# A change to a kernel

A Trainium2 kernel in Tile for eight cores. Each change is traced through the code before it is run; then its result is given, and at the end why.

## The inputs

From the reference program:

~~~python
D_MODEL = 1024
BATCH = 1
SEQ = 512
DEPTH = 1
DEC_BATCH = 1
DEC_SEQ = 512
PAST_LEN = 128
D_POOL = 512
POOL_WINDOWS = (2, 4, 8, 16)
N_POOL_GROUPS = len(POOL_WINDOWS)
POOL_GROUP = D_POOL // N_POOL_GROUPS
D_HYENA = 512
HYENA_ORDER = 2
SHORT_CONV = 3
FILTER_EMB = 33
FILTER_HIDDEN = 64
DECAY_TARGET = 1e-2
FAST_DECAY_PCT = 0.3
SLOW_DECAY_PCT = 1.5
N_BRANCH = 2
D_IN = D_POOL + (HYENA_ORDER + 1) * D_HYENA + N_BRANCH * D_MODEL
PEER_HEADS = 8
PEER_NKEYS = 128
PEER_EXPERTS = PEER_NKEYS * PEER_NKEYS
PEER_DQ = 256
PEER_DHALF = PEER_DQ // 2
PEER_TOPK = 16
TOKEN_BLOCK = 128
EPS = 1e-6
kernel_name = "pool_hyena_peer_gated_encoder"
_drawn_inputs = setup_float32
def setup_float32(seed: int = 0) -> dict:
    key = jax.random.key(0)
    ks = jax.random.split(key, 26)
    f32 = jnp.float32
    nrm = lambda k, shape, scale: jax.random.normal(k, shape, f32) * scale
    L_ = DEPTH
    return {
        "x_prompt": nrm(ks[0], (BATCH, SEQ, D_MODEL), 1.0),
        "x_sample": nrm(ks[1], (DEC_BATCH, DEC_SEQ, D_MODEL), 1.0),
        "norm1_g": 1.0 + nrm(ks[2], (L_, D_MODEL), 0.05),
        "w_in": nrm(ks[3], (L_, D_MODEL, D_IN), D_MODEL ** -0.5),
        "pool_w": nrm(ks[4], (L_, N_POOL_GROUPS, POOL_GROUP, POOL_GROUP), POOL_GROUP ** -0.5),
        "pool_scale": 1.0 + nrm(ks[5], (L_, D_POOL), 0.1),
        "conv_w": nrm(ks[6], (L_, SHORT_CONV, (HYENA_ORDER + 1) * D_HYENA), SHORT_CONV ** -0.5),
        "conv_b": nrm(ks[7], (L_, (HYENA_ORDER + 1) * D_HYENA), 0.01),
        "filt_w1": nrm(ks[8], (L_, FILTER_EMB, FILTER_HIDDEN), FILTER_EMB ** -0.5),
        "filt_b1": nrm(ks[9], (L_, FILTER_HIDDEN), 0.1),
        "filt_f1": 1.0 + nrm(ks[10], (L_, FILTER_HIDDEN), 0.1),
        "filt_w2": nrm(ks[11], (L_, FILTER_HIDDEN, FILTER_HIDDEN), FILTER_HIDDEN ** -0.5),
        "filt_b2": nrm(ks[12], (L_, FILTER_HIDDEN), 0.1),
        "filt_f2": 1.0 + nrm(ks[13], (L_, FILTER_HIDDEN), 0.1),
        "filt_w3": nrm(ks[14], (L_, FILTER_HIDDEN, 2 * D_HYENA), 0.04 * FILTER_HIDDEN ** -0.5),
        "hyena_bias": nrm(ks[15], (L_, D_HYENA), 1.0),
        "w_pool_out": nrm(ks[16], (L_, D_POOL, D_MODEL), D_POOL ** -0.5),
        "w_hyena_out": nrm(ks[17], (L_, D_HYENA, D_MODEL), D_HYENA ** -0.5),
        "w_o": nrm(ks[18], (L_, D_MODEL, D_MODEL), D_MODEL ** -0.5),
        "norm2_g": 1.0 + nrm(ks[19], (L_, D_MODEL), 0.05),
        "peer_wq": nrm(ks[20], (L_, D_MODEL, PEER_HEADS * PEER_DQ), D_MODEL ** -0.5),
        "peer_keys": nrm(ks[21], (L_, PEER_HEADS, 2, PEER_NKEYS, PEER_DHALF), PEER_DHALF ** -0.5),
        "peer_u": nrm(ks[22], (L_, PEER_EXPERTS, D_MODEL), D_MODEL ** -0.5),
        "peer_v": nrm(ks[23], (L_, PEER_EXPERTS, D_MODEL), PEER_TOPK ** -0.5),
        "normf_g": 1.0 + nrm(ks[24], (D_MODEL,), 0.05),
    }
def setup_float32(seed=0):
    import zlib
    import numpy as np
    out = dict(_drawn_inputs(seed))
    spreads = {}
    factors = {'conv_b': 4.427, 'filt_b1': 3.514, 'filt_f1': 5.539, 'filt_b2': 3.551, 'filt_f2': 6.09}
    for name, (base, spread) in spreads.items():
        noise = np.random.default_rng([zlib.crc32(name.encode()), seed]).standard_normal(out[name].shape)
        drawn = base * np.exp(spread * noise) if base else spread * noise
        out[name] = __import__('jax').numpy.asarray(drawn.astype(out[name].dtype))
    for name, factor in factors.items():
        out[name] = (out[name] * factor).astype(out[name].dtype)
    return out
def setup_inputs():
    return {k: jnp.asarray(v).astype(jnp.bfloat16) for k, v in setup_float32(0).items()}
~~~

## The kernel

This version passes the check below. Parts that the changes do not touch are left out, as marked.

~~~python
import math
from contextlib import ExitStack
import ml_dtypes
import numpy as np
import concourse.tile as tile
from concourse import bass, mybir
BF = mybir.dt.bfloat16
F32 = mybir.dt.float32
I32 = mybir.dt.int32
OP = mybir.AluOpType
ACT = mybir.ActivationFunctionType
AX = mybir.AxisListType
GROUP = [list(range(8))]
EPS = 1e-6
DBG = []
def input_shard_spec():
    return {}
def _tables():
    bf = ml_dtypes.bfloat16
    n = np.arange(512)
    ang = np.pi * np.outer(2 * n + 1, 2 * n + 1) / 2048.0
    c4, s4 = np.cos(ang), np.sin(ang)
# ... lines 23 to 45 left out
    return dict(
# ... lines 47 to 52 left out
        iota=np.tile(np.arange(128), (128, 1)).astype(bf),
        iotai=np.tile(np.arange(128), (128, 1)).astype(np.int32),
        selg=np.stack([np.arange(128)[None, :] == 64 + 16 * np.arange(2)[:, None] + p // 8 for p in range(128)]).astype(bf),
        sel=np.stack([np.arange(240) == 112 + p % 16 for p in range(128)]).astype(bf),
    )
def kernel(tc, ins, outs):
    nc = tc.nc
    with ExitStack() as es:
        _body(tc, nc, ins, outs, es)
def _body(tc, nc, ins, outs, es):
    T = {k: nc.inline_tensor(np.ascontiguousarray(v), name="tab_" + k) for k, v in _tables().items()}
    pool = lambda n: es.enter_context(tc.sbuf_pool(name=n, bufs=1))
    misc = pool("misc")
    RA, RB, RC, RE, RF, RP, RU, RM = (pool(n) for n in ("ra", "rb", "rc", "re", "rf", "rp", "ru", "rm"))
    class Bump:
        def __init__(self, p, start=0):
            self.p, self.at = p, start
        def tile(self, shape, dt, name):
            n = int(np.prod(shape[1:])) * (2 if dt == BF else 4)
            t = self.p.tile(shape, dt, name=name, offset=self.at)
            self.at += -(-n // 32) * 32
            return t
# ... lines 75 to 77 left out
    def mm(shape=(128, 512), tag="mm"):
        return psum.tile(list(shape), F32, name=tag, tag=tag, bufs=2)
    def tp(shape=(128, 8, 128)):
        return psum.tile(list(shape), BF, name="tp", tag="tp", bufs=2)
    def dump(name, ap, dt=F32):
        if name in DBG:
            d = nc.dram_tensor(name, list(ap.shape), dt)
            nc.gpsimd.dma_start(out=d[:], in_=ap)
    V = nc.vector
    A = nc.scalar
    PE = nc.tensor
    SP = nc.sync
    ET = mybir.EngineType
    G = nc.gpsimd
    ident = misc.tile([128, 128], BF, name="ident")
    x = RP.tile([128, 4, 1024], BF, name="x", offset=0)
    xT = RP.tile([128, 8, 512], BF, name="xT", offset=8192)
    w4 = RP.tile([128, 8, 4, 128], BF, name="w4", offset=16384)
    cs = RP.tile([128, 2, 4, 512], BF, name="cs", offset=24576)
    Rr = RE.tile([128, 512], F32, name="Rr", offset=14336)
    Dg = RE.tile([128, 4, 128], F32, name="Dg", offset=16384)
    xg = RE.tile([128, 4, 1024], BF, name="xg", offset=18432)
    wg = RE.tile([128, 8, 512], BF, name="wg", offset=26624)
    g1r = RA.tile([128, 1024], BF, name="g1r", offset=8192)
    g2r = RA.tile([128, 1024], BF, name="g2r", offset=10240)
    mctx = ExitStack()
    mctx.enter_context(tc.manual_schedule(engines={ET.PE, ET.Activation, ET.DVE, ET.SP}))
    epst = misc.tile([128, 1], F32, name="epst")
    V.memset(epst[:], EPS)
    wrm = misc.tile([128, 1], F32, name="wrm")
    A.activation(wrm[:], epst[:], ACT.Sin)
    pid2 = A.partition_id()
    wb = C0.tile([128, 128], BF, "wb")
    V.memset(wb[:], 0.0)
    ones = C0.tile([128, 128], F32, "ones")
    V.memset(ones[:], 1.0)
    vr = C0.tile([13, 128], BF, "vr")
    vf = C0.tile([4, 64], BF, "vf")
    zf = RF.tile([33, 2, 512], BF, name="zf", offset=4096)
    fw1 = C0.tile([33, 64], BF, "fw1")
    fw2 = C0.tile([64, 64], BF, "fw2")
    fw3 = C0.tile([64, 3, 128], BF, "fw3")
    SP.dma_start(out=ident[:], in_=T["eye"][:])
    SP.dma_start(out=g1r[:], in_=ins["norm1_g"][0:1, :].to_broadcast([128, 1024]))
    pid = SP.partition_id()
# ... lines 123 to 129 left out
    def load_w4(j, eng=SP, gg=g):
        eng.dma_start(out=w4[:, :, j], in_=w4v[:, :, j, bass.ds(gg, 1), :].rearrange("p k a c -> p k (a c)"))
    for k, nm in enumerate(("filt_f1", "filt_b1", "filt_f2", "filt_b2")):
        A.dma_start(out=vf[k:k + 1], in_=ins[nm][:, :])
    A.dma_start(out=fw1[:], in_=ins["filt_w1"][0])
    load_w4(3, A, g2)
    load_w4(2)
    SP.dma_start(out=zf[:], in_=T["z"][:].rearrange("(b e) t -> e b t", b=2))
    SP.dma_start(out=vr[0:9], in_=ins["conv_w"][0].rearrange("k (j g c) -> (k j) g c", g=4, c=128)[:, bass.ds(g, 1), :].rearrange("j g c -> j (g c)"))
    SP.dma_start(out=vr[9:12], in_=ins["conv_b"][0].rearrange("(j g c) -> j g c", g=4, c=128)[:, bass.ds(g, 1), :].rearrange("j g c -> j (g c)"))
    SP.dma_start(out=vr[12:13], in_=ins["pool_scale"][0].rearrange("(g c) -> g c", c=128)[bass.ds(g, 1), :])
    load_w4(1)
    SP.dma_start(out=fw2[:], in_=ins["filt_w2"][0])
    load_w4(0)
    for ab in range(2):
        SP.dma_start(out=cs[:, ab], in_=T["cs"][:, ab])
    SP.dma_start(out=fw3[:, 0:2], in_=ins["filt_w3"][0].rearrange("h (a g c) -> h a g c", a=2, g=4)[:, :, bass.ds(g, 1), :].rearrange("h a g c -> h a (g c)"))
    dec = RF.tile([128, 4, 128], BF, name="dec", offset=6144)
    SP.dma_start(out=dec[:], in_=T["dec"][bass.ds(g, 1)].rearrange("g p a c -> p (g a) c"))
    ks = RB.tile([128, 2, 4, 512], BF, name="ks", offset=16384)
    for ab in range(2):
        SP.dma_start(out=ks[:, ab], in_=T["ks"][:, ab])
    biasr = C0.tile([128, 128], BF, "biasr")
    SP.dma_start(out=biasr[:], in_=ins["hyena_bias"][0].rearrange("(g c) -> g c", c=128)[bass.ds(g, 1), :].to_broadcast([128, 128]))
    SP.dma_start(out=wg[:], in_=ins["w_in"][0, :, 2048:4096].rearrange("(k p) (g c) -> p k g c", p=128, g=4)[:, :, bass.ds(g, 1), :].rearrange("p k g c -> p k (g c)"))
    band = RF.tile([128, 4, 144], BF, name="band", offset=0)
    SP.dma_start(out=band[:], in_=T["band"][bass.ds(g, 1)].rearrange("g p a c -> p (g a) c"))
    pw = RC.tile([128, 128], BF, name="pw", offset=24576 + 6144)
    SP.dma_start(out=pw[:], in_=ins["pool_w"][0, bass.ds(g, 1)].rearrange("g c d -> (g c) d"))
    xo = misc.tile([128, 1024], BF, name="xo")
    wpo = RB.tile([128, 4, 1024], BF, name="wpo", offset=0)
    who = RB.tile([128, 4, 1024], BF, name="who", offset=8192)
    wo = RB.tile([128, 8, 1024], BF, name="wo", offset=16384)
    keys = RP.tile([128, 16, 128], BF, name="keys", offset=16384)
    SP.dma_start(out=wpo[:], in_=ins["w_pool_out"][0].rearrange("(k p) n -> p k n", p=128))
    SP.dma_start(out=who[:], in_=ins["w_hyena_out"][0].rearrange("(k p) n -> p k n", p=128))
    SP.dma_start(out=keys[:], in_=ins["peer_keys"][0].rearrange("h p (a k) c -> (h p a) k c", k=16))
    SP.dma_start(out=xo[0:64], in_=ins["x_prompt"][0, bass.ds(pid * 64, 64), :])
    SP.dma_start(out=xo[64:128], in_=ins["x_sample"][0, bass.ds(pid * 64, 64), :])
    SP.dma_start(out=g2r[:], in_=ins["norm2_g"][0:1, :].to_broadcast([128, 1024]))
    scratch = nc.dram_tensor("scratch", [4, 8], BF)
    def sp_after(i, ap):
        SP.dma_start(out=scratch[i:i + 1, 0:4], in_=ap)
    ust = {}
    UST = [(RP, 0), (RP, 4096), (RA, 12288), (RU, 0), (RU, 4096), (RP, 0), (RP, 4096), (RA, 12288)]
    def load_u(pr):
        p_, off = UST[pr]
        ust[pr] = u = p_.tile([128, 2, 1024], BF, name=f"ust{pr}", offset=off)
        SP.dma_start(out=u[:], in_=ins["peer_u"][0, bass.ds(pid * 2048 + pr * 256, 256)].rearrange("(i j) d -> j i d", i=2))
    UT = [None] * 16
    def ut_pe(i, tag="tp"):
        p = psum.tile([128, 8, 128], BF, name=tag, tag=tag, bufs=2)
        for k in range(8):
            PE.transpose(p[:, k], ust[i // 2][:, i % 2, k * 128:(k + 1) * 128], ident[:])
        return p
    def ut_ev(i, p, eng):
        UT[i] = RE.tile([128, 8, 128], BF, name=f"ut{i}", offset=i * 2048)
        (A.copy if eng is A else V.tensor_copy)(UT[i][:], p[:])
    mhalf = misc.tile([128, 1], F32, name="mhalf")
    V.memset(mhalf[:], -0.5)
    def rsqrt(out, a, b, r=slice(None)):
        G.tensor_tensor(out, a, b, OP.add)
        G.tensor_tensor(out, out, mhalf[r], OP.pow)
    def ut_block(i, eng):
        ut_ev(i, ut_pe(i), eng)
    def warm(n, t=None):
        p = mm((128, 4, 128))
        for b in range(n):
            PE.matmul(p[:, b % 4], lhsT=(t or wb)[:], rhs=(t or wb)[:], start=True, stop=True)
    ss = misc.tile([128, 4], F32, name="ss")
    rs = misc.tile([128, 4], F32, name="rs")
    def square(tt):
        junk = misc.tile([128, 8, 128], BF, name="junk", tag="junk")
        A.activation(junk[:].rearrange("p a b -> p (a b)"), x[:, tt], ACT.Square, scale=1.0 / 32, accum_out=ss[:, tt:tt + 1])
    def x_T(tt):
        p = tp() if tt < 2 else psum.tile([128, 8, 128], BF, name="mg", tag="mg", bufs=2)
        for k in range(8):
            PE.transpose(p[:, k], xg[:, tt, k * 128:(k + 1) * 128], ident[:])
        (V.tensor_copy if tt % 2 else A.copy)(xT[:, :, tt * 128:(tt + 1) * 128], p[:])
# ... lines 209 to 223 left out
    PU = [C0.tile([128, 514], BF, f"u{j}") for j in range(3)]
# ... lines 225 to 227 left out
    dg = C0.tile([128, 9, 128], BF, "dg")
    kpm = C0.tile([128, 4, 2, 128], BF, "kpm")
    Kr = C0.tile([128, 4, 128], BF, "Kr")
    Ki = C0.tile([128, 4, 128], BF, "Ki")
    bias5 = C0.tile([128, 128], F32, "bias5")
    fc = C0.tile([64, 4], F32, "fc")
    fcol = C0.tile([64, 4], F32, "fcol")
    FT = Bump(RC, C0.at)
    snd = RC.tile([128, 2, 8, 64], BF, name="snd", offset=24576)
    sgs = RC.tile([128, 4, 8, 64], BF, name="sgs", offset=24576 + 2048)
    E0, E1 = Bump(RE, 18432), Bump(RE, 10240)
    cv, pp = {}, {}
    def proj_mm(j, ks=range(8)):
        if 0 in ks:
            pp[j] = mm(tag="mm" if j == 0 else "mu")
        for k in ks:
            PE.matmul(pp[j][:], lhsT=w4[:, k, 1 + j], rhs=xT[:, k], start=(k == 0), stop=(k == 7))
    def proj_ev(j):
        V.tensor_tensor(PU[j][:, 1:513], pp[j][:], Rr[:], OP.mult)
    def conv(j):
        p = mm(tag="mg" if j == 1 else "mm")
        for k in range(3):
            PE.matmul(p[:], lhsT=dg[:, 3 * k + j], rhs=PU[j][:, k:k + 512], start=(k == 0), stop=(k == 2))
        cv[j] = p
    def row_scale(tt):
        rsqrt(rs[:, tt:tt + 1], ss[:, tt:tt + 1], epst[:])
        V.tensor_scalar(Dg[:, tt], ident[:], rs[:, tt:tt + 1], None, OP.mult)
# ... lines 255 to 265 left out
    MAG = float(1.5 * 2 ** 23)
    hc = [FT.tile([64, 512], BF, n) for n in ("hhi", "hlo", "fh2")]
    fu = FT.tile([64, 512], F32, "fu")
    frnd = FT.tile([64, 512], F32, "frnd")
    pf = {}
    def filt_mm(li):
        pf[li] = p = mm(tag="mg")
        if li == 0:
            for b in range(2):
                PE.matmul(p[0:64], lhsT=fw1[:], rhs=zf[:, b], start=(b == 0), stop=(b == 1))
        else:
            PE.matmul(p[0:64], lhsT=fw2[:], rhs=hc[0][:], start=True, stop=False)
            PE.matmul(p[0:64], lhsT=fw2[:], rhs=hc[1][:], start=False, stop=True)
    def filt_u(li):
        V.tensor_scalar(fu[:], pf[li][0:64], fcol[:, 2 * li:2 * li + 1], fcol[:, 2 * li + 1:2 * li + 2], OP.mult, OP.add)
    def filt_r(li):
        V.tensor_scalar(frnd[:], fu[:], MAG, -MAG, OP.add, OP.add)
        V.tensor_tensor(fu[:], fu[:], frnd[:], OP.subtract)
# ... lines 284 to 286 left out
    col = misc.tile([128, 13], F32, name="col")
# ... lines 288 to 298 left out
    xn = RP.tile([128, 8, 512], BF, name="xn", offset=0)
# ... lines 300 to 311 left out
    vb = E0.tile([128, 512], BF, "vb")
    zz = E0.tile([128, 512], BF, "zz")
    x0 = E0.tile([128, 512], BF, "x0")
    zt = E0.tile([128, 4, 128], BF, "zt")
# ... lines 316 to 333 left out
    for ab in range(2):
# ... lines 335 to 338 left out
        zb = E0.tile([128, 4, 128], BF, f"zb{ab}")
# ... lines 340 to 354 left out
    av = E1.tile([128, 4, 128], BF, "av")
    def spec(ft):
        pa = mm((128, 2, 128), tag="mg")
        for ab in range(2):
            for tt in range(4):
                PE.matmul(pa[:, ab], lhsT=ks[:, ab, tt, ft * 128:(ft + 1) * 128], rhs=kpm[:, tt, ab], start=(tt == 0), stop=(tt == 3))
        V.scalar_tensor_tensor(Kr[:, ft], pa[:, 0], 1.0 / 512, bias5[:], OP.mult, OP.add)
        V.tensor_scalar(Ki[:, ft], pa[:, 1], 1.0 / 512, None, OP.mult)
# ... lines 363 to 365 left out
    Yr = E0.tile([128, 4, 128], BF, "Yr")
    Yn = E0.tile([128, 4, 128], BF, "Yn")
    yt = E1.tile([128, 2, 4, 128], BF, "yt")
    pld = E1.tile([128, 512], BF, "pld")
    rcv = [M0.tile([128, 8, 64], BF, name=f"rcv{b}") for b in range(2)]
    sgr = M0.tile([128, 4, 8, 64], BF, name="sgr")
    kT = misc.tile([128, 16, 8, 16], BF, name="kT")
    def key_pe(hf, tag):
        p = psum.tile([128, 8, 128], BF, name=tag, tag=tag, bufs=2)
        for k in range(8):
            PE.transpose(p[:, k], keys[:, hf * 8 + k], ident[:])
        return p
    def key_ev(hf, p):
        A.copy(kT[:, :, :, hf * 8:hf * 8 + 8], p[:].rearrange("p k (l a) -> p l a k", a=8))
    with tc.collective(replica_groups=GROUP, shared_outs=[rcv[0][:], rcv[1][:], sgr[:]], sems=6) as cc:
        s = cc.sems
        def gate(b):
            p = mm(tag="mu")
            for k in range(8):
                PE.matmul(p[:], lhsT=wg[:, k, b * 128:(b + 1) * 128], rhs=xn[:, k], start=(k == 0), stop=(k == 7))
            A.activation(sgs[:, b].rearrange("p s t -> p (s t)"), p[:], ACT.Sigmoid)
            inc = cc.remote_dma_broadcast_einops(sgr[:, b], sgs[:, b], remote_sem=s[b], rearrange="R p S f -> S p R f")
            cc.wait_inc(s[b], inc, acquire=[sgr[:, b]])
# ... lines 389 to 416 left out
        wq = [RC.tile([128, 8, 512], BF, name=f"wq{c}", offset=c * 8192) for c in range(3)]
        def load_wq(c):
            SP.dma_start(out=wq[c][:], in_=ins["peer_wq"][0, :, c * 512:(c + 1) * 512].rearrange("(k p) n -> p k n", p=128))
# ... lines 420 to 433 left out
    xa = [RF.tile([128, 8, 8, 64 - 32 * b], BF, name=f"xa{b}", offset=b * 8192) for b in range(2)]
    xctx = ExitStack()
    xcc = xctx.enter_context(tc.collective(replica_groups=GROUP, shared_outs=[t[:] for t in xa], sems=2))
    wq.append(RC.tile([128, 8, 512], BF, name="wq3", offset=24576))
    load_wq(3)
    mT = M0.tile([128, 8, 128], BF, name="mT")
    sgv = sgr[:].rearrange("p b (s g) t -> p g b s t", s=2)
    mx, px = {}, {}
    for b, w in ((0, wpo), (1, who)):
        for hf in range(2):
            px[hf, b] = p = mm((128, 4, 128), tag=("mm", "mu")[b])
            mx[hf, b] = RA.tile([128, 4, 128], BF, name=f"mxt{hf}{b}", offset=2048 + (hf * 2 + b) * 1024)
# ... lines 446 to 450 left out
    def mul(hf, b, d0, d1):
        V.tensor_tensor(mx[hf, b][:, d0:d1].rearrange("p b (s t) -> p b s t", s=2),
                        px[hf, b][:, d0:d1].rearrange("p b (s t) -> p b s t", s=2), sgv[:, 2 * b + hf, d0:d1], OP.mult)
    def add(hf, d0, d1):
        V.tensor_tensor(mT[:, hf * 4 + d0:hf * 4 + d1], mx[hf, 0][:, d0:d1], mx[hf, 1][:, d0:d1], OP.add)
    mul(0, 0, 0, 3)
# ... lines 457 to 466 left out
    h = misc.tile([128, 1024], F32, name="h")
    hg = RA.tile([128, 1024], F32, name="hg", offset=4096)
    ss2 = misc.tile([128, 2], F32, name="ss2")
# ... lines 470 to 474 left out
    for hf in range(2):
        hs = slice(hf * 512, (hf + 1) * 512)
        V.tensor_tensor(h[:, hs], ph[hf][:], xo[:, hs], OP.add)
        junk = misc.tile([128, 8, 128], BF, name="junk", tag="junk")
# ... lines 479 to 482 left out
    rs2 = misc.tile([128, 1], F32, name="rs2")
    A.activation(rs2[:], ss2[:, 1:2], ACT.Sqrt, bias=ss2[:, 0:1])
    V.reciprocal(rs2[:], rs2[:])
    xno2 = misc.tile([128, 1024], BF, name="xno2", tag="xno")
    xoT2 = misc.tile([128, 8, 128], BF, name="xoT2", tag="xnoT")
# ... lines 488 to 490 left out
    for hf in (1, 0):
        p = psum.tile([128, 8, 128], BF, name="mu", tag="mu", bufs=2)
# ... lines 493 to 506 left out
    gscr = nc.dram_tensor("gscr", [32, 256], I32)
    xscr = nc.dram_tensor("xscr", [32, 8, 1024], BF)
    gp = [misc.tile([128, 2, 16], I32, name=f"gp{c}") for c in range(2)]
    dots = [misc.tile([128, 16], F32, name=f"dots{c}") for c in range(2)]
    gact = [misc.tile([128, 16], F32, name=f"gact{c}") for c in range(2)]
    selg = misc.tile([128, 2, 128], BF, name="selg")
    xbc = [RM.tile([128, 1024], BF, name=f"xbc{c}", offset=c * 2048) for c in range(2)]
    iota = misc.tile([128, 128], BF, name="iota")
    iotai = misc.tile([128, 128], I32, name="iotai")
    sel = misc.tile([128, 240], BF, name="sel")
    nfg = misc.tile([128, 1024], BF, name="nfg")
    SP.dma_start(out=iotai[:], in_=T["iotai"][:])
    hhl = RP.tile([128, 2, 1024], BF, name="hhl", offset=28672)
    hb = misc.tile([128, 1], F32, name="hb")
    V.memset(hb[:], 0.5)
    qT = M1.tile([128, 16, 128], BF, name="qT")
    sc = RA.tile([128, 16, 128], F32, name="sc", offset=0)
    tv = misc.tile([128, 16, 16], F32, name="tv")
    def q_part(c):
        p = mm((128, 4, 128))
        for b in range(4):
            for k in range(8):
                PE.matmul(p[:, b], lhsT=wq[c][:, k, b * 128:(b + 1) * 128], rhs=xoT2[:, k], start=(k == 0), stop=(k == 7))
        A.copy(qT[:, 4 * c:4 * c + 4], p[:])
    def s_part(c):
        p = mm((128, 4, 128), tag="mg")
        for b in range(4):
            PE.matmul(p[:, b], lhsT=qT[:, 4 * c + b], rhs=kT[:, 4 * c + b].rearrange("p a k -> p (a k)"), start=True, stop=True)
        V.scalar_tensor_tensor(sc[:, 4 * c:4 * c + 4].bitcast(I32), p[:].bitcast(I32), -128,
                               iotai[:].unsqueeze(1).to_broadcast([128, 4, 128]), OP.bitwise_and, OP.bitwise_or)
        for l in range(4 * c, 4 * c + 4):
            V.max(out=tv[:, l, 0:8], in_=sc[:, l])
            V.match_replace(out=sc[:, l], in_to_replace=tv[:, l, 0:8], in_values=sc[:, l], imm_value=-3e38)
            V.max(out=tv[:, l, 8:16], in_=sc[:, l])
    pkT = misc.tile([128, 3, 128, 2], BF, name="pkT")
    def picks():
        ti = M1.tile([128, 8, 2, 16], I32, name="ti")
        tvv = tv[:].rearrange("p (h a) r -> p h a r", a=2)
        V.tensor_scalar(ti[:, :, 0], tvv[:, :, 0].bitcast(I32), 127, 7, OP.bitwise_and, OP.logical_shift_left)
        V.tensor_scalar(ti[:, :, 1], tvv[:, :, 1].bitcast(I32), 127, None, OP.bitwise_and)
        dv = M1.tile([128, 8, 2, 16], F32, name="dv")
        V.tensor_tensor(dv[:], tvv, tvv[:, :, :, 0:1].to_broadcast([128, 8, 2, 16]), OP.subtract)
        V.tensor_scalar(dv[:, :, 0], dv[:, :, 0], -0.5, None, OP.add)
        cd = M1.tile([128, 8, 54], F32, name="cd")
        ci = M1.tile([128, 8, 54], I32, name="ci")
        o = 0
        for (r0, nr, ns) in ((0, 1, 16), (1, 1, 8), (2, 2, 5), (4, 4, 3), (8, 8, 1)):
            n = nr * ns
            sh = [128, 8, nr, ns]
            V.tensor_tensor(cd[:, :, o:o + n].rearrange("p h (r s) -> p h r s", s=ns),
                            dv[:, :, 0, r0:r0 + nr].unsqueeze(3).to_broadcast(sh),
                            dv[:, :, 1, 0:ns].unsqueeze(2).to_broadcast(sh), OP.add)
            V.tensor_tensor(ci[:, :, o:o + n].rearrange("p h (r s) -> p h r s", s=ns),
                            ti[:, :, 0, r0:r0 + nr].unsqueeze(3).to_broadcast(sh),
                            ti[:, :, 1, 0:ns].unsqueeze(2).to_broadcast(sh), OP.bitwise_or)
            o += n
        V.scalar_tensor_tensor(cd[:].bitcast(I32), cd[:].bitcast(I32), -16384, ci[:], OP.bitwise_and, OP.bitwise_or)
        bs = M1.tile([128, 8, 16], F32, name="bs")
        for hh in range(8):
            V.max(out=bs[:, hh, 0:8], in_=cd[:, hh])
            V.match_replace(out=cd[:, hh], in_to_replace=bs[:, hh, 0:8], in_values=cd[:, hh], imm_value=-3e38)
            V.max(out=bs[:, hh, 8:16], in_=cd[:, hh])
        pki = M1.tile([128, 3, 128], I32, name="pki")
        bsi = bs[:].rearrange("p h r -> p (h r)").bitcast(I32)
        V.tensor_scalar(pki[:, 0], bsi, 7, 127, OP.logical_shift_right, OP.bitwise_and)
        V.tensor_scalar(pki[:, 1], bsi, 127, None, OP.bitwise_and)
        V.tensor_scalar(pki[:, 2], bsi, -16384, None, OP.bitwise_and)
        gi = M1.tile([128, 8, 2, 16], I32, name="gi")
        rg = slice(64, 96)
        V.tensor_scalar(gi[rg, :, 0], bs[rg].bitcast(I32), 16383, None, OP.bitwise_and)
        pk = M1.tile([128, 3, 128], BF, name="pk")
        V.tensor_copy(pk[:, 0:2], pki[:, 0:2])
        ex = M1.tile([128, 8, 16], F32, name="ex")
        A.activation(ex[:].rearrange("p h r -> p (h r)"), pki[:, 2].bitcast(F32), ACT.Exp, bias=hb[:])
        for i in (13, 14):
            ut_block(i, V)
        es_ = misc.tile([128, 8], F32, name="es_")
        V.tensor_reduce(es_[:], ex[:], AX.X, OP.add)
        V.reciprocal(es_[:], es_[:])
        V.tensor_tensor(pk[:, 2].rearrange("p (h r) -> p h r", h=8), ex[:], es_[:].unsqueeze(2).to_broadcast([128, 8, 16]), OP.mult)
        V.tensor_tensor(gi[rg, :, 1].bitcast(F32), ex[rg], es_[rg].unsqueeze(2).to_broadcast([32, 8, 16]), OP.mult)
        SP.dma_start(out=gscr[:], in_=gi[rg].rearrange("t h a k -> t (h a k)"))
        for c in range(2):
            SP.dma_start(out=gp[c][:], in_=gscr[16 * c:16 * c + 16].rearrange("t (h a k) -> (t h) a k", h=8, a=2))
        return pk
    def picks_T(pk):
        p = tp((128, 3, 128))
        for b in range(3):
            PE.transpose(p[:, b], pk[:, b], ident[:])
        V.tensor_copy(pkT[:], p[:].unsqueeze(3).to_broadcast([128, 3, 128, 2]))
    H = [None] * 16
    def u_half(i, hf):
        if hf == 0:
            H[i] = RE.tile([128, 768], BF, name=f"h{i}", offset=((i + 16) % 17) * 2048)
        p = mm(tag="mu")
        w = (512, 256)[hf]
        for k in range(8):
            PE.matmul(p[:, 0:w], lhsT=UT[i][:, k], rhs=xa[hf][:, :, k].rearrange("p s (q t) -> p q s t", t=16),
                      start=(k == 0), stop=(k == 7))
        A.activation(H[i][:, hf * 512:hf * 512 + w], p[:, 0:w], ACT.Gelu_apprx_tanh)
    Gs = [RA.tile([128, 8, 16, 32], BF, name=f"gs{b}", offset=(b % 2) * 8192) for b in range(3)]
    Gr = [RB.tile([128, 8, 16, 32], BF, name=f"gr{b}", offset=(b + b // 2) * 8192) for b in range(3)]
    iob = iota[:].rearrange("p (a b) -> p a b", b=2).unsqueeze(1)
    NT = 16
    DQ = [0, 1, 2, 3, 6, 7]
    OHs = {}
    def oh(c):
        sh = [128, NT, 64, 2]
        oj = RP.tile(sh, BF, name=f"oj{c}", offset=(c % 2) * 8192)
        oi = RP.tile(sh, BF, name=f"oi{c}", offset=(c % 2) * 8192 + 4096)
        tk = slice(DQ[c] * NT, (DQ[c] + 1) * NT)
        V.tensor_tensor(oj[:], iob.to_broadcast(sh), pkT[:, 1, tk].unsqueeze(2).to_broadcast(sh), OP.is_equal)
        V.tensor_tensor(oi[:], iob.to_broadcast(sh), pkT[:, 0, tk].unsqueeze(2).to_broadcast(sh), OP.is_equal)
        V.tensor_tensor(oi[:], oi[:], pkT[:, 2, tk].unsqueeze(2).to_broadcast(sh), OP.mult)
        OHs[c] = (oj, oi)
    def g_mm(c):
        oj, oi = OHs[c]
        for t4 in range(NT // 4):
            p = mm((128, 4, 128), tag=("mg", "mm")[t4 % 2])
            for b in range(4):
                t = t4 * 4 + b
                PE.matmul(p[:, b], lhsT=oj[:, t].rearrange("p a b -> p (a b)"), rhs=oi[:, t].rearrange("p a b -> p (a b)"), start=True, stop=True)
            tok = c * NT + t4 * 4
            gdst = Gs[tok // 32][:].rearrange("p s i t -> p (s i) t")[:, :, tok % 32:tok % 32 + 4]
            A.copy(gdst, p[:].rearrange("p t e -> p e t"))
    def a_mul(i, b):
        hv = H[i][:, b * 256:(b + 1) * 256].rearrange("p (q s t) -> p q s t", q=2, s=8)
        V.tensor_tensor(hv, hv, Gr[b][:, :, i].rearrange("p s (q t) -> p q s t", q=2), OP.mult)
    mctx.close()
    mctx = ExitStack()
    mctx.enter_context(tc.manual_schedule(engines={ET.PE, ET.Activation, ET.DVE, ET.Pool, ET.SP}))
    free = [(RP, 20480 + 2048 * j) for j in range(4)] + [(RB, 16384 + 2048 * j) for j in range(4)] + [(RM, 4096 + 2048 * j) for j in range(3)]
    queue = [(t, c, k) for t in "uv" for c in range(2) for k in range(16)]
    rowt = {}
    pend = [[], []]
    def gather():
        free.extend(pend.pop(0))
        pend.append([])
        while queue and free:
            t, c, k = key = queue.pop(0)
            p_, off = slot = free.pop(0)
            r = p_.tile([128, 1024], BF, name=f"g{t}{c}_{k}", offset=off)
            G.indirect_dma_start(out=r[:], out_offset=None, in_=ins["peer_" + t][0],
                                 in_offset=bass.IndirectOffsetOnAxis(ap=gp[c][:, 0, k:k + 1], axis=0))
            rowt[key] = (r, slot)
    accq = []
    left = [16, 16]
    def acc_done(c, k, slot):
        pend[-1].append(slot)
        left[c] -= 1
        if left[c] == 0:
            A.activation(gact[c][:], dots[c][:], ACT.Gelu_apprx_tanh)
            V.tensor_tensor(gact[c][:], gact[c][:], gp[c][:, 1].bitcast(F32), OP.mult)
    def dot(c, k, eng=A):
        r, slot = rowt["u", c, k]
        if eng is V:
            V.scalar_tensor_tensor(r[:], r[:], 1.0, xbc[c][:], OP.mult, OP.mult, accum_out=dots[c][:, k:k + 1])
            acc_done(c, k, slot)
        else:
            V.tensor_tensor(r[:], r[:], xbc[c][:], OP.mult)
            accq.append((c, k))
    def accs(n):
        for _ in range(n):
            c, k = accq.pop(0)
            r, slot = rowt["u", c, k]
            junk = misc.tile([128, 8, 128], BF, name="junk", tag="junk")
            A.activation(junk[:].rearrange("p a b -> p (a b)"), r[:], ACT.Copy, accum_out=dots[c][:, k:k + 1])
            acc_done(c, k, slot)
    udo = [(c, k) for c in range(2) for k in range(16)]
    vsc = [(c, k) for c in range(2) for k in range(16)]
    vad = list(vsc)
    def dotn(n, eng=A):
        for _ in range(n):
            dot(*udo.pop(0), eng)
    def scales(n):
        for _ in range(n):
            if vsc:
                c, k = vsc.pop(0)
                r = rowt["v", c, k][0]
                if k % 4 == 0:
                    V.tensor_scalar(r[:], r[:], gact[c][:, k:k + 1], None, OP.mult)
                else:
                    A.activation(r[:], r[:], ACT.Copy, scale=gact[c][:, k:k + 1])
    def adds(n):
        for _ in range(n):
            c, k = vad.pop(0)
            b = 1
            while k & b:
                lo = rowt["v", c, (k - b) & -(2 * b)][0]
                hi, slot = rowt["v", c, (k & -(2 * b)) + b]
                V.tensor_tensor(lo[:], lo[:], hi[:], OP.add)
                pend[-1].append(slot)
                b *= 2
    def vwork(n):
        for _ in range(n):
            scales(1)
            adds(1)
    Vt = RC.tile([128, 16, 1024], BF, name="Vt", offset=0)
    with tc.collective(replica_groups=GROUP, shared_outs=[t[:] for t in Gr], sems=4) as cc:
        s = cc.sems
        q_part(0)
        sp_after(3, qT[0:1, 0, 0:4])
        load_u(2)
        load_u(3)
# ... lines 711 to 715 left out
        SP.dma_start(out=iota[:], in_=T["iota"][:])
        SP.dma_start(out=sel[:], in_=T["sel"][:])
        SP.dma_start(out=selg[:], in_=T["selg"][:])
        SP.dma_start(out=xscr[:], in_=xno2[64:96].unsqueeze(1).to_broadcast([32, 8, 1024]))
        for c in range(2):
            SP.dma_start(out=xbc[c][:], in_=xscr[16 * c:16 * c + 16].rearrange("t h d -> (t h) d"))
        SP.dma_start(out=nfg[:], in_=ins["normf_g"][:].rearrange("(a n) -> a n", a=1).to_broadcast([128, 1024]))
        q_part(2)
        s_part(1)
        q_part(3)
        s_part(2)
        halves = [(i, hf) for i in range(16) for hf in range(2)]
        u_half(*halves[0])
        s_part(3)
        pk = None
        GN = [16, 18, 19, 22, 24, 26]
        for n in range(1, 32):
            u_half(*halves[n])
            if n > 12:
                gather()
            if 1 <= n <= 9 or n == 12:
                ut_block(3 + n, A)
            if n == 2:
                load_u(7)
                for i in range(0, 16, 2):
                    SP.dma_start(out=Vt[:, i:i + 2], in_=ins["peer_v"][0, bass.ds(pid * 2048 + i * 128, 256)].rearrange("(i j) d -> j i d", i=2))
            if n == 10:
                pk = picks()
                gather()
            if n == 12:
                picks_T(pk)
                oh(0)
                oh(1)
            if n in (21, 23, 25, 27, 28, 29, 30, 31) and accq:
                accs(1)
            if n in GN:
                c = GN.index(n)
                if 0 < c < 5:
                    oh(c + 1)
                g_mm(c)
                if c % 2:
                    b = c // 2
                    inc = cc.remote_dma_broadcast_einops(Gr[b][:], Gs[b][:], remote_sem=s[b], rearrange="R p S i t -> S p R i t")
                    cc.wait_inc(s[b], inc, acquire=[Gr[b][:]])
                if c == 3:
                    free += [(RA, 8192 + 2048 * j) for j in range(4)]
                if c == 5:
                    free += [(RP, 8192 + 2048 * j) for j in range(4)]
                if 1 <= c < 5:
                    dotn((2, 2, 2, 3)[c - 1])
            if n in (27, 28, 29, 30):
                dotn(1, V)
                if n > 28:
                    dotn(1)
                for i in range(4 * (n - 27), 4 * (n - 27) + 4):
                    if i < 14:
                        a_mul(i, 0)
        dotn(1, V)
        for i in range(14, 16):
            a_mul(i, 0)
        free += [(RB, 2048 * j) for j in range(4)]
    G.tensor_copy(hhl[:, 0], h[:])
    G.tensor_tensor(hhl[:, 1], h[:], hhl[:, 0], OP.subtract)
    prc = {q: RP.tile([128, 1024], BF, name=f"prc{q}", offset=(q if q < 4 else q + 2) * 2048) for q in DQ}
    fin = [RF.tile([128, 1024], BF, name=f"fin{q}", offset=q * 2048) for q in range(8)]
    ss3 = misc.tile([128, 4, 2], F32, name="ss3")
    pts = {}
    rows = [outs[q // 4][0].rearrange("(r q a) f -> q r a f", q=4, a=16)[q % 4] for q in range(8)]
    with tc.collective(replica_groups=GROUP, shared_outs=[p_[:] for p_ in list(prc.values()) + fin], sems=18) as cc:
        s = cc.sems
        def v_half(q, hf):
            if hf == 0:
                pts[q] = RU.tile([128, 1024], BF, name=f"pt{q}", offset=(q % 2) * 4096)
            pt = pts[q]
            hs = slice(hf * 512, (hf + 1) * 512)
            p = mm(tag="mu")
            for i in range(16):
                PE.matmul(p[:], lhsT=H[i][:, DQ.index(q) * 128:DQ.index(q) * 128 + 128], rhs=Vt[:, i, hs], start=(i == 0), stop=(i == 15))
            A.copy(pt[:, hs], p[:])
            if q == 7:
                inc = cc.remote_dma_broadcast_einops(prc[q][:, hs], pt[:, hs], remote_sem=s[7 + hf], rearrange="R (S a) f -> S (R a) f")
                cc.wait_inc(s[7 + hf], inc, acquire=[prc[q][:, hs]])
            elif hf:
                inc = cc.remote_dma_broadcast_einops(prc[q][:], pt[:], remote_sem=s[q], rearrange="R (S a) f -> S (R a) f")
                cc.wait_inc(s[q], inc, acquire=[prc[q][:]])
        yos = {}
        sums = {}
        def new_yo(j):
            yos[j] = RU.tile([128, 1024], BF, name=f"yo{j}", offset=2048 + (j % 2) * 4096)
            return yos[j]
        def root(j, r):
            A.activation(ss3[r, j, 1:2], ss3[r, j, 0:1], ACT.Sqrt, bias=epst[r])
        def scale_rows(j, r, hh):
            V.scalar_tensor_tensor(new_yo(j)[r], hh, ss3[r, j, 1:2], nfg[r], OP.mult, OP.mult)
        def pair(j):
            r = slice(32 * j, 32 * j + 32)
            sums[j] = t = RA.tile([128, 2, 1024], F32, name=f"sum{j}", offset=0)
            for hf in range(2):
                hs = slice(hf * 512, (hf + 1) * 512)
                p = mm()
                for c in range(2):
                    if j == 2:
                        PE.matmul(p[:], lhsT=selg[:, c], rhs=rowt["v", c, 0][0][:, hs], start=(c == 0), stop=(c == 1))
                    else:
                        q = 2 * j + c
                        PE.matmul(p[:], lhsT=sel[:, 112 - 16 * q:240 - 16 * q], rhs=prc[q][:, hs], start=(c == 0), stop=(c == 1))
                V.tensor_tensor(t[r, 0, hs], p[r], h[r, hs], OP.add)
        def pair_norm(j):
            r = slice(32 * j, 32 * j + 32)
            A.activation(sums[j][r, 1], sums[j][r, 0], ACT.Square, scale=1.0 / 32, accum_out=ss3[r, j, 0:1])
            root(j, r)
            V.reciprocal(ss3[r, j, 1:2], ss3[r, j, 1:2])
        def send_rows(q, j, r):
            inc = cc.remote_dma_broadcast_einops(fin[q][:], yos[j][r], remote_sem=s[9 + q], repeat="R a f -> S (R a) f")
            cc.wait_inc(s[9 + q], inc, acquire=[fin[q][:]])
        def send_pair(j):
            r = slice(32 * j, 32 * j + 32)
            scale_rows(j, r, sums[j][r, 0])
            for q in (2 * j, 2 * j + 1):
                send_rows(q, j, slice(q * 16, q * 16 + 16))
        def store(*qs):
            for q in qs:
                SP.dma_start(out=rows[q], in_=fin[q][:])
        def finish(j):
            pair(j)
            pair_norm(j)
            send_pair(j)
            store(2 * j, 2 * j + 1)
        v_half(0, 0)
        gather()
        accs(len(accq))
        dotn(3)
        dotn(1, V)
        v_half(0, 1)
        gather()
        accs(len(accq))
        dotn(3)
        dotn(2, V)
        v_half(1, 0)
        gather()
        accs(len(accq))
        dotn(3)
        dotn(2, V)
        for i in range(8):
            a_mul(i, 1)
        v_half(1, 1)
        gather()
        accs(len(accq))
        dotn(len(udo), V)
        for i in range(8, 16):
            a_mul(i, 1)
        scales(4)
        v_half(2, 0)
        free += [(RB, 8192 + 2048 * j) for j in range(4)]
        gather()
        vwork(3)
        finish(0)
        v_half(2, 1)
        gather()
        vwork(4)
        v_half(3, 0)
        gather()
        vwork(3)
        for i in range(8):
            a_mul(i, 2)
        v_half(3, 1)
        gather()
        vwork(3)
        for i in range(8, 16):
            a_mul(i, 2)
        v_half(6, 0)
        free += [(RB, 24576 + 2048 * j) for j in range(4)]
        gather()
        vwork(3)
        finish(1)
        v_half(6, 1)
        gather()
        vwork(16)
        v_half(7, 0)
        r6 = slice(96, 112)
        hh6 = RP.tile([128, 1024], F32, name="hh6", offset=20480)
        p6 = []
        for hf in range(2):
            hs = slice(hf * 512, (hf + 1) * 512)
            p = mm()
            PE.matmul(p[:], lhsT=sel[:, 16:144], rhs=prc[6][:, hs], start=True, stop=True)
            p6.append(p)
        for hf in range(2):
            hs = slice(hf * 512, (hf + 1) * 512)
            V.tensor_tensor(hh6[r6, hs], p6[hf][r6], h[r6, hs], OP.add)
        junk = misc.tile([128, 8, 128], BF, name="junk", tag="junk")
        A.activation(junk[r6].rearrange("p a b -> p (a b)"), hh6[r6], ACT.Square, scale=1.0 / 32, accum_out=ss3[r6, 3, 0:1])
        root(3, r6)
        V.reciprocal(ss3[r6, 3, 1:2], ss3[r6, 3, 1:2])
        scale_rows(3, r6, hh6[r6])
        v_half(7, 1)
        finish(2)
        send_rows(6, 3, r6)
        sp_after(1, pts[7][0:1, 512:516])
        store(6)
        cols = [slice(0, 512), slice(512, 768), slice(768, 1024)]
        p7 = [mm(tag="mg"), mm(tag="mg"), mm()]
        ss7 = misc.tile([16, 6], F32, name="ss7")
        hn = RP.tile([16, 1024], F32, name="hn", offset=24576)
        yo7 = RB.tile([16, 1024], BF, name="yo7", offset=0)
# ... lines 921 to 926 left out
        def sq7(n):
            w = cols[n].stop - cols[n].start
            junk = misc.tile([128, 8, 128], BF, name="junk", tag="junk")
            A.activation(junk[0:16, 0:w // 128].rearrange("p a b -> p (a b)"), p7[n][0:16, 0:w], ACT.Square, scale=1.0 / 32, accum_out=ss7[:, n:n + 1])
        def hn7(n):
            V.tensor_tensor(hn[:, cols[n]], p7[n][0:16, 0:cols[n].stop - cols[n].start], nfg[0:16, cols[n]], OP.mult)
        sq7(0)
        hn7(0)
        V.tensor_scalar(ss7[:, 3:4], ss7[:, 0:1], EPS, None, OP.add)
        sq7(1)
        hn7(2)
        sq7(2)
        hn7(1)
        V.tensor_tensor(ss7[:, 3:4], ss7[:, 3:4], ss7[:, 1:2], OP.add)
        A.activation(ss7[:, 4:5], ss7[:, 2:3], ACT.Sqrt, bias=ss7[:, 3:4])
        V.reciprocal(ss7[:, 4:5], ss7[:, 4:5])
# ... lines 943 to 951 left out
~~~

## The check

Each version is built for the chip and then run in the instruction-level simulator with its race detector on. The run must end, and the outputs must be finite and agree with the reference within bounds. A version can fail by a data race, a semaphore race, a deadlock, NaN or inf, wrong values, a read of memory that it has not written, or a refusal by the build. The simulator fills memory that was never written with NaN and refuses most reads of bytes that still belong to an earlier tile. Tile gives a tile its slot at its first write; tiles of one tag take their slots in the order in which the code first writes them, while other ready work may be reordered; a deadlock over slots is found when the kernel is built.

## Change 1, to the kernel above

~~~diff
--- before.py
+++ after.py
@@ -167,7 +167,7 @@
     SP.dma_start(out=xo[0:64], in_=ins["x_prompt"][0, bass.ds(pid * 64, 64), :])
     SP.dma_start(out=xo[64:128], in_=ins["x_sample"][0, bass.ds(pid * 64, 64), :])
     SP.dma_start(out=g2r[:], in_=ins["norm2_g"][0:1, :].to_broadcast([128, 1024]))
-    scratch = nc.dram_tensor("scratch", [4, 8], BF)
+    scratch = nc.dram_tensor("scratch", [8, 8], BF)
     def sp_after(i, ap):
         SP.dma_start(out=scratch[i:i + 1, 0:4], in_=ap)
     ust = {}
@@ -534,9 +534,12 @@
             PE.matmul(p[:, b], lhsT=qT[:, 4 * c + b], rhs=kT[:, 4 * c + b].rearrange("p a k -> p (a k)"), start=True, stop=True)
         V.scalar_tensor_tensor(sc[:, 4 * c:4 * c + 4].bitcast(I32), p[:].bitcast(I32), -128,
                                iotai[:].unsqueeze(1).to_broadcast([128, 4, 128]), OP.bitwise_and, OP.bitwise_or)
-        for l in range(4 * c, 4 * c + 4):
+        ls = range(4 * c, 4 * c + 4)
+        for l in ls:
             V.max(out=tv[:, l, 0:8], in_=sc[:, l])
+        for l in ls:
             V.match_replace(out=sc[:, l], in_to_replace=tv[:, l, 0:8], in_values=sc[:, l], imm_value=-3e38)
+        for l in ls:
             V.max(out=tv[:, l, 8:16], in_=sc[:, l])
     pkT = misc.tile([128, 3, 128, 2], BF, name="pkT")
     def picks():
@@ -564,7 +567,9 @@
         bs = M1.tile([128, 8, 16], F32, name="bs")
         for hh in range(8):
             V.max(out=bs[:, hh, 0:8], in_=cd[:, hh])
+        for hh in range(8):
             V.match_replace(out=cd[:, hh], in_to_replace=bs[:, hh, 0:8], in_values=cd[:, hh], imm_value=-3e38)
+        for hh in range(8):
             V.max(out=bs[:, hh, 8:16], in_=cd[:, hh])
         pki = M1.tile([128, 3, 128], I32, name="pki")
         bsi = bs[:].rearrange("p h r -> p (h r)").bitcast(I32)
@@ -578,7 +583,7 @@
         V.tensor_copy(pk[:, 0:2], pki[:, 0:2])
         ex = M1.tile([128, 8, 16], F32, name="ex")
         A.activation(ex[:].rearrange("p h r -> p (h r)"), pki[:, 2].bitcast(F32), ACT.Exp, bias=hb[:])
-        for i in (13, 14):
+        for i in (11, 12):
             ut_block(i, V)
         es_ = misc.tile([128, 8], F32, name="es_")
         V.tensor_reduce(es_[:], ex[:], AX.X, OP.add)
@@ -635,7 +640,7 @@
     mctx.close()
     mctx = ExitStack()
     mctx.enter_context(tc.manual_schedule(engines={ET.PE, ET.Activation, ET.DVE, ET.Pool, ET.SP}))
-    free = [(RP, 20480 + 2048 * j) for j in range(4)] + [(RB, 16384 + 2048 * j) for j in range(4)] + [(RM, 4096 + 2048 * j) for j in range(3)]
+    free = [(RP, 20480 + 2048 * j) for j in range(4)] + [(RB, 16384 + 2048 * j) for j in range(4)] + [(RU, 2048 * j) for j in range(4)] + [(RF, 12288 + 2048 * j) for j in range(2)] + [(RM, 4096 + 2048 * j) for j in range(3)]
     queue = [(t, c, k) for t in "uv" for c in range(2) for k in range(16)]
     rowt = {}
     pend = [[], []]
@@ -652,11 +657,11 @@
     accq = []
     left = [16, 16]
     def acc_done(c, k, slot):
-        pend[-1].append(slot)
+        if slot[0] not in (RU, RF):
+            pend[-1].append(slot)
         left[c] -= 1
         if left[c] == 0:
             A.activation(gact[c][:], dots[c][:], ACT.Gelu_apprx_tanh)
-            V.tensor_tensor(gact[c][:], gact[c][:], gp[c][:, 1].bitcast(F32), OP.mult)
     def dot(c, k, eng=A):
         r, slot = rowt["u", c, k]
         if eng is V:
@@ -683,20 +688,29 @@
             if vsc:
                 c, k = vsc.pop(0)
                 r = rowt["v", c, k][0]
-                if k % 4 == 0:
+                if k == 0:
+                    V.tensor_tensor(gact[c][:], gact[c][:], gp[c][:, 1].bitcast(F32), OP.mult)
+                if k % (4 if c else 2) == 0:
                     V.tensor_scalar(r[:], r[:], gact[c][:, k:k + 1], None, OP.mult)
                 else:
                     A.activation(r[:], r[:], ACT.Copy, scale=gact[c][:, k:k + 1])
+    late = []
+    def add_pair(c, k, b):
+        lo = rowt["v", c, (k - b) & -(2 * b)][0]
+        hi, slot = rowt["v", c, (k & -(2 * b)) + b]
+        V.tensor_tensor(lo[:], lo[:], hi[:], OP.add)
+        pend[-1].append(slot)
+        if k & (2 * b):
+            late.append((c, k, 2 * b))
     def adds(n):
         for _ in range(n):
-            c, k = vad.pop(0)
-            b = 1
-            while k & b:
-                lo = rowt["v", c, (k - b) & -(2 * b)][0]
-                hi, slot = rowt["v", c, (k & -(2 * b)) + b]
-                V.tensor_tensor(lo[:], lo[:], hi[:], OP.add)
-                pend[-1].append(slot)
-                b *= 2
+            c, k = vad.pop(0) if vad else (0, 0)
+            prev = late[:]
+            late.clear()
+            if k & 1:
+                add_pair(c, k, 1)
+            for a in prev:
+                add_pair(*a)
     def vwork(n):
         for _ in range(n):
             scales(1)
@@ -724,34 +738,38 @@
         s_part(1)
         q_part(3)
         s_part(2)
+        def load_v(a, b):
+            for i in range(a, b, 2):
+                SP.dma_start(out=Vt[:, i:i + 2], in_=ins["peer_v"][0, bass.ds(pid * 2048 + i * 128, 256)].rearrange("(i j) d -> j i d", i=2))
         halves = [(i, hf) for i in range(16) for hf in range(2)]
         u_half(*halves[0])
         s_part(3)
         pk = None
-        GN = [16, 18, 19, 22, 24, 26]
+        GN = {13: 0, 14: 1, 16: 2, 20: 3, 23: 4, 28: 5}
+        OHN = {10: (0, 1), 13: (2,), 16: (3,), 20: (4,), 24: (5,)}
+        DOT = {13: "A", 14: "AA", 15: "A", 16: "A", 17: "AA", 18: "A", 19: "A", 20: "AA", 21: "V", 22: "AA", 24: "V", 25: "A", 26: "V", 27: "A", 28: "V", 29: "A", 30: "V", 31: "A"}
         for n in range(1, 32):
             u_half(*halves[n])
-            if n > 12:
+            if n > 10:
                 gather()
-            if 1 <= n <= 9 or n == 12:
+            if 1 <= n <= 7 or 10 <= n <= 12:
                 ut_block(3 + n, A)
             if n == 2:
                 load_u(7)
-                for i in range(0, 16, 2):
-                    SP.dma_start(out=Vt[:, i:i + 2], in_=ins["peer_v"][0, bass.ds(pid * 2048 + i * 128, 256)].rearrange("(i j) d -> j i d", i=2))
+                load_v(0, 4)
+            if n == 8:
+                pk = picks()
+                load_v(4, 8)
+                gather()
             if n == 10:
-                pk = picks()
-                gather()
-            if n == 12:
                 picks_T(pk)
-                oh(0)
-                oh(1)
-            if n in (21, 23, 25, 27, 28, 29, 30, 31) and accq:
+            if n in (13, 17):
+                sp_after(4 + n // 16, H[n // 2 - 1][0:1, 0:4])
+                load_v(*((8, 12) if n == 13 else (12, 16)))
+            if n >= 16 and accq:
                 accs(1)
             if n in GN:
-                c = GN.index(n)
-                if 0 < c < 5:
-                    oh(c + 1)
+                c = GN[n]
                 g_mm(c)
                 if c % 2:
                     b = c // 2
@@ -761,16 +779,14 @@
                     free += [(RA, 8192 + 2048 * j) for j in range(4)]
                 if c == 5:
                     free += [(RP, 8192 + 2048 * j) for j in range(4)]
-                if 1 <= c < 5:
-                    dotn((2, 2, 2, 3)[c - 1])
-            if n in (27, 28, 29, 30):
-                dotn(1, V)
-                if n > 28:
-                    dotn(1)
-                for i in range(4 * (n - 27), 4 * (n - 27) + 4):
-                    if i < 14:
+            for c in OHN.get(n, ()):
+                oh(c)
+            for e in DOT.get(n, ""):
+                dotn(1, A if e == "A" else V)
+            if n >= 21:
+                for i in range(14):
+                    if 21 + i * 10 // 14 == n:
                         a_mul(i, 0)
-        dotn(1, V)
         for i in range(14, 16):
             a_mul(i, 0)
         free += [(RB, 2048 * j) for j in range(4)]
@@ -809,7 +825,7 @@
             V.scalar_tensor_tensor(new_yo(j)[r], hh, ss3[r, j, 1:2], nfg[r], OP.mult, OP.mult)
         def pair(j):
             r = slice(32 * j, 32 * j + 32)
-            sums[j] = t = RA.tile([128, 2, 1024], F32, name=f"sum{j}", offset=0)
+            sums[j] = t = RA.tile([128, 1, 1024], F32, name=f"sum{j}", offset=(j % 2) * 4096)
             for hf in range(2):
                 hs = slice(hf * 512, (hf + 1) * 512)
                 p = mm()
@@ -820,11 +836,6 @@
                         q = 2 * j + c
                         PE.matmul(p[:], lhsT=sel[:, 112 - 16 * q:240 - 16 * q], rhs=prc[q][:, hs], start=(c == 0), stop=(c == 1))
                 V.tensor_tensor(t[r, 0, hs], p[r], h[r, hs], OP.add)
-        def pair_norm(j):
-            r = slice(32 * j, 32 * j + 32)
-            A.activation(sums[j][r, 1], sums[j][r, 0], ACT.Square, scale=1.0 / 32, accum_out=ss3[r, j, 0:1])
-            root(j, r)
-            V.reciprocal(ss3[r, j, 1:2], ss3[r, j, 1:2])
         def send_rows(q, j, r):
             inc = cc.remote_dma_broadcast_einops(fin[q][:], yos[j][r], remote_sem=s[9 + q], repeat="R a f -> S (R a) f")
             cc.wait_inc(s[9 + q], inc, acquire=[fin[q][:]])
@@ -836,62 +847,70 @@
         def store(*qs):
             for q in qs:
                 SP.dma_start(out=rows[q], in_=fin[q][:])
-        def finish(j):
+        def finish_a(j):
+            r = slice(32 * j, 32 * j + 32)
             pair(j)
-            pair_norm(j)
+            junk = misc.tile([128, 8, 128], BF, name="junk", tag="junk")
+            A.activation(junk[r].rearrange("p a b -> p (a b)"), sums[j][r, 0], ACT.Square, scale=1.0 / 32, accum_out=ss3[r, j, 0:1])
+            root(j, r)
+        def finish_b(j):
+            r = slice(32 * j, 32 * j + 32)
+            V.reciprocal(ss3[r, j, 1:2], ss3[r, j, 1:2])
             send_pair(j)
             store(2 * j, 2 * j + 1)
+        def a_muls(b, i0=0, i1=16):
+            for i in range(i0, i1):
+                a_mul(i, b)
+        accs(len(accq))
         v_half(0, 0)
         gather()
-        accs(len(accq))
         dotn(3)
         dotn(1, V)
+        accs(len(accq))
         v_half(0, 1)
         gather()
+        dotn(3)
+        dotn(1, V)
         accs(len(accq))
-        dotn(3)
-        dotn(2, V)
         v_half(1, 0)
         gather()
+        dotn(len(udo) - 2)
+        dotn(len(udo), V)
+        a_muls(1)
         accs(len(accq))
-        dotn(3)
-        dotn(2, V)
-        for i in range(8):
-            a_mul(i, 1)
+        scales(5)
         v_half(1, 1)
         gather()
-        accs(len(accq))
-        dotn(len(udo), V)
-        for i in range(8, 16):
-            a_mul(i, 1)
-        scales(4)
+        free += [(RB, 8192 + 2048 * j) for j in range(4)]
+        vwork(7)
         v_half(2, 0)
-        free += [(RB, 8192 + 2048 * j) for j in range(4)]
         gather()
-        vwork(3)
-        finish(0)
+        vwork(5)
         v_half(2, 1)
         gather()
-        vwork(4)
+        vwork(1)
+        finish_a(0)
+        vwork(3)
         v_half(3, 0)
         gather()
         vwork(3)
-        for i in range(8):
-            a_mul(i, 2)
+        finish_b(0)
+        a_muls(2, 0, 8)
         v_half(3, 1)
         gather()
-        vwork(3)
-        for i in range(8, 16):
-            a_mul(i, 2)
+        a_muls(2, 8, 16)
+        vwork(4)
         v_half(6, 0)
         free += [(RB, 24576 + 2048 * j) for j in range(4)]
         gather()
-        vwork(3)
-        finish(1)
+        vwork(5)
         v_half(6, 1)
         gather()
-        vwork(16)
+        vwork(1)
+        finish_a(1)
+        vwork(10)
         v_half(7, 0)
+        finish_a(2)
         r6 = slice(96, 112)
         hh6 = RP.tile([128, 1024], F32, name="hh6", offset=20480)
         p6 = []
@@ -906,10 +925,11 @@
         junk = misc.tile([128, 8, 128], BF, name="junk", tag="junk")
         A.activation(junk[r6].rearrange("p a b -> p (a b)"), hh6[r6], ACT.Square, scale=1.0 / 32, accum_out=ss3[r6, 3, 0:1])
         root(3, r6)
+        finish_b(1)
         V.reciprocal(ss3[r6, 3, 1:2], ss3[r6, 3, 1:2])
+        finish_b(2)
         scale_rows(3, r6, hh6[r6])
         v_half(7, 1)
-        finish(2)
         send_rows(6, 3, r6)
         sp_after(1, pts[7][0:1, 512:516])
         store(6)
~~~

### Trace

1. Hunks in order.
 - `scratch` grows to [8, 8].
 - The `V.max`/`match_replace`/`V.max` triples on `sc`, `tv`, `cd` and `bs` become three loops each.
 - `picks` evicts UT blocks 11, 12 instead of 13, 14.
 - `free` gains four RU slots and two RF slots, and `acc_done` does not recycle them.
 - The `gact` product moves into `scales` at k == 0, and the DVE/ACT split of the scales changes.
 - `adds` becomes deferred through `late`.
 - The main loop gets new positions for `picks`, `picks_T`, `oh`, `g_mm`, dots, `a_mul` and the Vt loads.
 - `sum{j}` shrinks to 4096 bytes at RA 0 or 4096.
 - `finish` splits into `finish_a` and `finish_b`, and the tail order changes.

2. `scratch`: `sp_after(4 + n // 16, H[n // 2 - 1]...)` gives row 4 with H[5] at n=13 and row 5 with H[7] at n=17. H[5] is written at n=10 and H[7] at n=14, so the reads follow the writes. Rows 4 and 5 did not exist before, so no other caller shares them.

3. Split max loops: each l or hh owns its own row of `sc`/`cd` and its own 16 columns. All first maxima precede the replaces, which precede the second maxima. The values are identical.

4. UT coverage: n=1..7 does 4..10, `picks` at n=8 does 11 and 12, and n=10..12 does 13..15. UT[i] is needed at n=2i: UT[4] at n=8, UT[11] at n=22, UT[15] at n=30. Only `load_u(7)` sits in the loop (n=2). It overwrites ust2 at RA 12288, whose blocks 4 and 5 were transposed at n=1 and n=2 before it.

5. Does `oh(0)` at n=10 overwrite staging still needed? oj0 takes RP 0..4096 (ust5, blocks 10, 11, done by n=8). oi0 takes RP 4096..8192 (ust6, blocks 12, 13). `ut_block(13)` at n=10 stands above `picks_T` and `oh(0)`, so its transposes come first.
 - oh(2) at n=13 follows g_mm(0) in that trip.
 - oh(3) at n=16 follows g_mm(1) at n=14.
 - oh(4) at n=20 follows g_mm(2) at n=16.
 - oh(5) at n=24 follows g_mm(3) at n=20.
 
 Each g_mm(c) also comes after its oh(c). Gs1 (RA 8192..16384) is first written at n=16, after ust7's last block at n=12. Gs2 over Gs0 starts at n=23, after the send at n=14.

6. Are the new slots idle at the first gather (n=8)? RU 0..8192 held ust3 (blocks 6, 7: n=3, 4) and ust4 (blocks 8, 9: n=5, 6). In RF, xa0 is 8·8·64·2 = 8192 bytes and xa1 is 4096 at 8192, so both end at 12288. Slots 12288 and 14336 lie above, inside the 16384 bytes that `fin` already uses. The base offset of M1 is left out. `picks` still finishes before the first gather, and qT is dead after `s_part(3)`.

7. Gather trace. The first gather takes 17 slots: u0 k0..15 and u1 k0. RU holds u0 k8..11, RF holds k12, 13, and RM holds k14, 15 and u1 k0. A slot pended in trip m is free at gather m+2.
 - The ACT accumulations run one per trip from n=16: dots 0..10 at n=16..26, then 12, 13, 15, 17, 19 at n=27..31. Never-empty check: dot 19 is multiplied at n=29 and taken at n=31.
 - u1 k1 comes at n=18, k2 at 19, k3 at 20, k4..8 at 21 (RA's four plus one), then k9..12 at n=22..25, k13 at 26, k14 at 28. At n=29 come k15 and v0 0..2, then v0 3 at n=30 and v0 4 at n=31.
 - The DOT table holds 22 dots. The last, index 21, is u1 k5, gathered at n=21 and used at n=31.

8. Can a RU or RF row still be live when `fin` or `pt` claims its bytes? Row 13 is accumulated at n=28, row 12 at n=27, rows 8..10 at n=24..26, and row 11 by DVE at n=21. All are before the last collective. Never recycling them also keeps later v rows out of `pt`, `yo` and `fin` bytes.

9. Tail gathers.
 - After `free += RB 0..` there are four free plus two pended: v0 5..10.
 - Next two: v0 11, 12.
 - Next four: v0 13..15 and v1 0.
 - Here `len(udo)` is 2, so `dotn(len(udo) - 2)` does none and DVE takes dots 30, 31. Then left[1] is 0, and left[0] was 0 at n=29.
 - `scales(5)` needs v0 0..4, present.
 - After v_half(1,1): v1 1..4 arrive; vwork(7) scales v0 5..11, present.
 - After v_half(2,0): v1 5..10; vwork(5) scales v0 12..15 and v1 0, where gact[1] has its Gelu already.
 - After v_half(2,1): v1 11..14; four more scales reach v1 4.
 - After v_half(3,0): v1 15. No lookup in `rowt` precedes its gather.

10. Does the deferred tree finish? k=7: 6+=7 at call 8, 4+=6 at call 9, 0+=4 at call 10; row 4 got 5 at call 6 and row 0 got 2 at call 5. k=15 needs three calls after its own: 12+=14, 8+=12, 0+=8. For c=1 that is 32+3 = 35. The vwork counts are 7+5+1+3+3+4+5+1+10 = 39, all before `finish_a(2)`. An empty `vad` yields (0, 0), which adds nothing. The gact product is emitted on DVE before the first scale of each c.

11. `a_mul(i, 0)`: i=0, 1 at n=21, i=7, 8 at n=26, i=13 at n=30; H[13]'s first half is n=26. Gr0 is sent at n=14. `a_muls(1)` precedes v_half(2,0) and the release of RB 8192. `a_muls(2, ...)` ends before v_half(6,0) and the release of RB 24576.

12. Vt: four calls cover 0..4, 4..8, 8..12, 12..16. The first write stays at n=2, after `q_part(3)` read wq3. SP's extra waits are on ACT's earlier writes of H, so they point backward in program order and form no cycle.

13. Tail buffers: sum0 at RA 0, sum1 at 4096, sum2 at 0 after `finish_b(0)`. RA slots start at 8192. Nothing reads `[r, 1]` any more; Square goes to `junk`. yo1 (RU 6144) is scaled and sent before yo3 takes its bytes; yo2 replaces yo0 after `finish_b(0)`. `hh6` takes RP 20480..24576, which may have held a v row, but `pair(2)` now stands before it, the last reader of v rows. PSUM tag `mm` has two buffers: pair(2)'s two are drained by DVE before the p6 pair needs them. Semaphores s[13], s[14] for q=4, 5 are still incremented by one send each.

14. `finish_a` and `finish_b` keep matching start quadrants for `t[r]`, `p[r]`, `h[r]` and `nfg[r]`; the Trainium skill's Vector page asks that two SBUF inputs start in one quadrant, which `r = slice(32 * j, ...)` gives. `V.reciprocal` follows `root` for each j. p6's prc[6] and pair(1)'s prc 2, 3 are waited on after every core has emitted their sends, with no send placed behind those waits that a peer needs first.

15. Weighing: no fault was found. The riskiest access is the reuse of RF 12288..16384 for gathered rows under `fin[6]` and `fin[7]`. It is closed by `accs(1)` at n=27 and n=28, before the third collective. A lesser risk is M1's base, which is in lines left out. The forecast is a pass.

Verdict before the run: it passes the check (chance of passing: 86 in 100).

### Result

The version passed the check.

## Why change 1 passed

A near version deadlocked:

~~~text
concourse.bass_interp.DeadlockException: Deadlock detected!
Tile sum2_2618 (needed by I-2622, InstTensorTensor from kernel.py::838) is waiting for a slot of tag 'offset=0 bytes=8192 bufs=1 align_bytes=32' of pool 'ra' (bufs=1); all of that tag's slots are held by sum1_2581.
Tile mm_2630 (needed by I-2631, InstMatmult from kernel.py::919) is waiting for a slot of tag 'mm' (without tag= or offset=, a tile's tag is its name) of pool 'ps' (bufs=2); all of that tag's slots are held by mm_2619, mm_2623.
If the tiles on a line above must be live at the same time, raise bufs= for their tag or give some of them another tag.
[cut]
~~~

From that version to this one:

~~~diff
--- before.py
+++ after.py
@@ -826,5 +826,5 @@
         def pair(j):
             r = slice(32 * j, 32 * j + 32)
-            sums[j] = t = RA.tile([128, 2, 1024], F32, name=f"sum{j}", offset=0)
+            sums[j] = t = RA.tile([128, 1, 1024], F32, name=f"sum{j}", offset=(j % 2) * 4096)
             for hf in range(2):
                 hs = slice(hf * 512, (hf + 1) * 512)
@@ -851,5 +851,6 @@
             r = slice(32 * j, 32 * j + 32)
             pair(j)
-            A.activation(sums[j][r, 1], sums[j][r, 0], ACT.Square, scale=1.0 / 32, accum_out=ss3[r, j, 0:1])
+            junk = misc.tile([128, 8, 128], BF, name="junk", tag="junk")
+            A.activation(junk[r].rearrange("p a b -> p (a b)"), sums[j][r, 0], ACT.Square, scale=1.0 / 32, accum_out=ss3[r, j, 0:1])
             root(j, r)
         def finish_b(j):
~~~

The place most likely to break is the new tail order. `finish_a(2)` is now written before `finish_b(1)`, so `pair(2)` writes sum2 while sum1 still awaits its last reader, `scale_rows(j, r, sums[j][r, 0])` inside `send_pair(1)`.

The line that keeps this right is `sums[j] = t = RA.tile([128, 1, 1024], F32, name=f"sum{j}", offset=(j % 2) * 4096)`. Each sum takes 1·1024·4 = 4096 bytes. Sum1 sits at 4096..8192 and sum2 at 0..4096, where sum0's last read came earlier, in `finish_b(0)`. The halving needs the other hunk too: Square now writes `junk` instead of `sums[j][r, 1]`.

The near version kept `[128, 2, 1024]` at `offset=0`, the message's "offset=0 bytes=8192". There sum2's first write, I-2622, waits for sum1's slot. The reader that would free the slot stands later on DVE, whose order `manual_schedule` fixes. The message's second line follows: pair(2)'s two `mm` tiles, likely mm_2619 and mm_2623, are not drained, so the matmul I-2631, likely p6's first, gets no buffer.

The rule is stated under "The check": a slot is taken at first write, and a deadlock over slots is found when the kernel is built. Before the change, `finish(1)` ended before `finish(2)` began.

On a chip. No chip run of this version is shown, and a pass in the simulator leaves that open.

The trace in hindsight. The forecast was right. Step 13 decided it: "sum0 at RA 0, sum1 at 4096, sum2 at 0 after `finish_b(0)`". It closes the real risk, but it does not say that sum1 is still live when sum2 is first written, and step 15 ranks the RF rows as the riskiest place instead.

One detail is false: step 15 says "before the third collective". The printed code opens four `tc.collective` contexts. `accs(1)` at n=27 and n=28 runs inside the third, the one over `Gr`, and `fin` belongs to the fourth; step 8's "before the last collective" is right, so the argument holds. The recount confirms 17 first slots, 22 dots in the loop, 35 add calls needed against 39 made, and v1 15 gathered after `v_half(3, 0)`.

Step 6 rested on the left-out base of M1. The pass settles that doubt for the checker, and likewise the doubt over the RF and RU rows.

To carry over. When a stage is split and the first half of a later item moves ahead of the second half of an earlier one on manually ordered engines, check that each buffer carried between the halves has a slot the earlier item does not still hold.
